# A change to a kernel

A Trainium2 kernel in raw Bass. Each change is traced through the code before it is run; then its result is given, and at the end why.

## The inputs

From the reference program:

~~~python
D_MODEL = 1024
BATCH = 1
SEQ = 512
DEPTH = 1
GRID_W = 64
CTX_LEN = 256
N_ADA = 6
DIFF_HEADS = 8
DIFF_DH = 64
Q_W = 2 * DIFF_HEADS * DIFF_DH
K_W = 2 * DIFF_HEADS * DIFF_DH
V_W = DIFF_HEADS * 2 * DIFF_DH
ATTN_OUT = V_W
Q_BLK = 128
ROPE_BASE = 10000.0
SGU_CHUNK = 128
SGU_GROUPS = 8
SGU_W = 1024
SGU_GROUP_W = SGU_W // SGU_GROUPS
Z_W = 2 * SGU_W
GATE_W = 2 * D_MODEL
IN_W = Q_W + K_W + V_W + Z_W + GATE_W
PEER_HEADS = 8
PEER_N_KEYS = 128
PEER_N_EXPERTS = PEER_N_KEYS * PEER_N_KEYS
PEER_TOPK = 16
PEER_PK_DIM = 128
PEER_Q_DIM = 2 * PEER_PK_DIM
PEER_BLK = 128
RMS_EPS = 1e-6
DEPTH_2 = 2
N_MIXERS = 2
RWKV_HEAD = 64
RWKV_HEADS = D_MODEL // RWKV_HEAD
DECAY_LORA = 64
AAA_LORA = 64
MV_LORA = 32
GATE_LORA = 160
GN_EPS = 64e-5
N_RWKV_BRANCHES = 6
ATT_HEADS = 16
QK_HEAD = 64
V_HEAD = 64
Q_LORA = 256
KV_LORA = 128
IDX_HEADS = 8
IDX_DIM = 64
TOPK_MAX = 256
Q_BLOCK = 128
DSA_IN = Q_LORA + KV_LORA + IDX_DIM + IDX_HEADS
REL_BUCKETS = 32
REL_MAX_DIST = 128
def setup_inputs(seed=0):
    out = dict(first_inputs(seed))
    for name, value in second_inputs(seed + 1).items():
        if name != "x":
            out[name + "_2"] = value
    return out
def setup_inputs(seed=0):
    import zlib
    import numpy as np
    out = dict(_drawn_inputs(seed))
    spreads = {}
    factors = {'g_pre_mix': 4.968,
     'g_post_mix': 6.045,
     'g_post_ffn': 8.0,
     'b_gate': 8.0,
     'lambda_q1': 4.087,
     'lambda_q2': 8.0,
     'lambda_k2': 3.921,
     'subln_g': 7.364,
     'sgu_ln_g': 7.849,
     'sgu_ln_b': 7.892,
     'sgu_b': 7.763,
     'rwkv_w1_2': 5.348,
     'rwkv_w2_2': 5.242,
     'rwkv_a0_2': 5.475,
     'rwkv_k_k_2': 8.0,
     'rwkv_k_a_2': 5.014,
     'rwkv_lnx_g_2': 8.0,
     'rwkv_lnx_b_2': 8.0,
     'dsa_q_norm_g_2': 8.0,
     'dsa_kv_norm_g_2': 8.0,
     'dsa_kidx_g_2': 8.0,
     'dsa_kidx_b_2': 8.0,
     'ffn_conv_b_2': 5.959}
    for name, (base, spread) in spreads.items():
        noise = np.random.default_rng([zlib.crc32(name.encode()), seed]).standard_normal(out[name].shape)
        drawn = base * np.exp(spread * noise) if base else spread * noise
        out[name] = __import__('jax').numpy.asarray(drawn.astype(out[name].dtype))
    for name, factor in factors.items():
        out[name] = (out[name] * factor).astype(out[name].dtype)
    return out
~~~

## The kernel

This version passes the check below. Parts that the changes do not touch are left out, as marked.

~~~python
from contextlib import ExitStack, contextmanager
import numpy as np
import concourse.bass as bass
from concourse import mybir
F32 = mybir.dt.float32
F32R = mybir.dt.float32r
U32 = mybir.dt.uint32
ALU = mybir.AluOpType
ACT = mybir.ActivationFunctionType
AX = mybir.AxisListType
P = 128
D = 1024
T = 512
CTX = 256
KD = D // P
TT = T // P
W = 512
HEADS = 16
DH = 64
LK = T + CTX
# ... lines 21 to 34 left out
        first = min([SEM_BASE, *(sem.num for sem in also)])
        nc.all_engine_barrier(sems_to_clear=range(first, SEM_BASE + len(names)))
def gather_semaphores(nc, ctx, table, slots):
    first = GATHER_BASE[table]
    return [ctx.enter_context(nc.semaphore(f"{table}{n}_rows_loaded", num=first + n)) for n in range(slots)]
class Steps:
    def __init__(self, eng, sem):
        self.eng, self.sem, self.n = eng, sem, 0
    def __call__(self, ins, wait=True):
        ins.then_inc(self.sem, 1)
# ... lines 45 to 49 left out
def tensors(nc, ctx):
    def sb(name, shape, dt=F32):
        return ctx.enter_context(nc.sbuf_tensor(name, shape, dt, allow_name_mangling=True))
    def ps(name, shape, dt=F32):
        return ctx.enter_context(nc.psum_tensor(name, shape, dt, allow_name_mangling=True))
    return sb, ps
def root_reciprocal(pool, steps, out, src, eps, mhalf):
    steps(pool.tensor_scalar(out, src, eps, None, ALU.add))
    return pool.tensor_tensor(out, out, mhalf, ALU.pow)
def over_partitions(row):
    return row.to_broadcast([P, row.shape[1]])
# ... lines 61 to 67 left out
def split_pair(nc, ctx, name, tokens=T):
    sb, _ = tensors(nc, ctx)
    return tuple(sb(f"{name}_{part}", [P, KD, tokens], F32R) for part in ("hi", "lo"))
def split_lo(dve, split, i, acc, hi_done, copied):
    cols = slice(i * P, (i + 1) * P)
    dve.wait_ge(hi_done, i + 1)
    dve.tensor_tensor(split[1][:, :, cols], acc[:, i % 2], split[0][:, :, cols].bitcast(F32), ALU.subtract).then_inc(copied, 1)
def diff_attention(nc, d, split, kept, kept_loaded):
    VH = 8
# ... lines 77 to 88 stand in the diff
        q, k, ident = kept
        keys_kept, queries_kept = kept_loaded
        hold = sb("at_hold", [P, (TT + KT) * D + P])
        v = sb("at_v", [P, KT, D])
        qT = sb("at_qT", [P, KD, T])
# ... lines 94 to 111 stand in the diff
                return q[:, i], qT[:, :, i * P:(i + 1) * P]
# ... lines 113 to 132 stand in the diff
                for n, (what, i) in enumerate(order):
                    if (what, i) == ("q", 0):
                        pe.wait_ge(queries_kept, 16)
                    if n >= 2:
# ... lines 137 to 192 stand in the diff
                    act.activation(tile_of(what, i)[1], turned_out(n), ACT.Copy,
# ... lines 194 to 221 stand in the diff
                for n in range(1, len(order), 2):
                    what, i = order[n]
                    dve.wait_ge(turned, n + 1)
                    if what == "q":
# ... lines 226 to 232 stand in the diff
                step.wait()
                dve.sem_inc(lam_summed, 1)
# ... lines 235 to 241 stand in the diff
                    step(dve.scalar_tensor_tensor(rs[:, 1, m:m + 1], rs[:, 1, m:m + 1], lam[:, 5:6], st[:, m, 2:3],
                                                  ALU.mult, ALU.mult))
                    if m >= 2:
# ... lines 245 to 281 stand in the diff
    U, V, GA, GS, Y = 3 * D, 4 * D, 5 * D, 6 * D, 0
    first_col = [V, V + W, U, U + W, D, D + W, 2 * D, 2 * D + W, 0, W, GA, GA + W, GS, GS + W, Y, Y + W]
    KV, Q = (4, 5, 6, 7), (8, 9)
    tiles = [6 if b in KV else 4 for b in range(NB)]
    before = [sum(tiles[:b]) for b in range(NB + 1)]
    bank_at = [before[b] + (2 + G if b > 4 else 0) + (2 * TT if b > Q[-1] else 0) for b in range(NB)]
    SUM = bank_at[4] + tiles[4]
    MIX, TURN = SUM + 2, bank_at[Q[-1]] + tiles[Q[-1]]
# ... lines 290 to 292 left out
    with phase(nc, "r0_loaded", "r1_loaded", "r2_loaded", "r3_loaded", "r4_loaded", "r5_loaded", "r6_loaded", "r7_loaded",
               "s0_stored", "s1_stored", "s2_stored", "s3_stored", "s4_stored", "s5_stored", "s6_stored", "s7_stored",
               "small_loaded", "w_hi", "w_lo", "slice_used", "unit_done", "gelu_done", "averaged", "rooted", "v_done", "mixed",
               "gated", "turned", "hi_done", "lo_done", "copied", "ga_done", "gs_done", "rotated", "c_loaded", "silu_done",
               "x0_loaded", "x1_loaded", "x2_loaded", "x3_loaded", "x4_loaded", "x5_loaded",
               "a0_loaded", "a1_loaded", "a2_loaded", "a3_loaded", "a0_begun", "a1_begun", "a2_begun", "a3_begun", "squared", "row_rooted", "row_scaled", "row_turned", "row_out",
               "silu_room", "fold_done", "mod_summed", "mod_out", "mod_turned", "mod_added", "h_hi", "h_full", "h_lo",
               "m0_loaded", "m1_loaded", "m2_loaded", "m3_loaded", "added_up", "late_summed", "late_row", "late_stored",
               "pool_steps", "dve_steps") as (
            r0_loaded, r1_loaded, r2_loaded, r3_loaded, r4_loaded, r5_loaded, r6_loaded, r7_loaded,
            s0_stored, s1_stored, s2_stored, s3_stored, s4_stored, s5_stored, s6_stored, s7_stored,
            small_loaded, w_hi, w_lo, slice_used, unit_done, gelu_done, averaged, rooted, v_done, mixed,
            gated, turned, hi_done, lo_done, copied, ga_done, gs_done, rotated, c_loaded, silu_done,
            x0_loaded, x1_loaded, x2_loaded, x3_loaded, x4_loaded, x5_loaded,
            a0_loaded, a1_loaded, a2_loaded, a3_loaded, a0_begun, a1_begun, a2_begun, a3_begun, squared, row_rooted, row_scaled, row_turned, row_out,
            silu_room, fold_done, mod_summed, mod_out, mod_turned, mod_added, h_hi, h_full, h_lo,
            m0_loaded, m1_loaded, m2_loaded, m3_loaded, added_up, late_summed, late_row, late_stored,
            pool_steps, dve_steps), ExitStack() as ctx:
        sb, ps = tensors(nc, ctx)
# ... lines 312 to 314 left out
        with ExitStack() as own:
            early, _ = tensors(nc, own)
            total = early("ip_late", [P, 4, D])
            piece = early("ip_piece", [P, 4, D])
        s = split_pair(nc, ctx, "ip_s")
        with ExitStack() as own:
            early, _ = tensors(nc, own)
            rows = early("ip_rows", [P, XT, D])
            xT = early("ip_xT", [P, KD, LK])
        h = split_pair(nc, ctx, "ip_h", LK)
# ... lines 325 to 337 left out
        st = sb("ip_st", [P, TT, 2, 6])
        mv = sb("ip_mv", [P, TT, 2])
        rs = sb("ip_rs", [P, TT])
        mhalf = sb("ip_mhalf", [P, 1])
        ident = sb("ip_ident", [P, P])
# ... lines 343 to 352 left out
        ss = sb("ip_ss", [P, XT])
# ... lines 354 to 358 left out
        junk = stage[:, 0:2].rearrange("p a w -> p (a w)")
        gs = z[:, :, D:2 * D]
# ... lines 361 to 374 left out
        def free(eng, m):
# ... lines 376 to 382 left out
            elif TURN <= m < TURN + 2 * TT:
                eng.wait_ge(lo_done, (m - TURN) // 2 + 1)
# ... lines 385 to 395 left out
        def row_turn(i):
            return acc[:, i % 2 * 2:i % 2 * 2 + 2, :].rearrange("p b w -> p (b w)").rearrange("p (k t) -> p k t", k=KD)
# ... lines 398 to 400 left out
        with nc.Block() as block:
# ... lines 402 to 557 left out
            def _(act):
# ... lines 559 to 563 left out
                def scale_rows(n):
                    i = row_order[n]
                    act.wait_ge(row_rooted, n + 1)
                    act.activation(rows[:, i], rows[:, i], ACT.Copy, scale=rstd[:, i:i + 1]).then_inc(row_scaled, 1)
                def split_h(u, k):
                    act.activation(h[0][:, k, side(u)], xT[:, k, side(u)], ACT.Identity, bias=vec[:, k, u:u + 1],
                                   scale=gain[:, k, u:u + 1]).then_inc(h_hi, 1)
# ... lines 571 to 599 left out
                for b in range(NB):
# ... lines 601 to 618 left out
                    if b in (12, 13):
                        for t in range(TT):
                            act.wait_ge(copied, copied_before[b] + t + 1)
                            act.activation(gs[:, t, cols(b)], gs[:, t, cols(b)], ACT.Sigmoid).then_inc(gs_done, 1)
            @block.gpsimd
            def _(pool):
                steps = Steps(pool, pool_steps)
                steps(pool.memset(mhalf[:], -0.5))
                steps(pool.memset(xhalf[:], -0.5))
                for n, i in enumerate(row_order):
                    pool.wait_ge(squared, n + 1)
                    root_reciprocal(pool, steps, rstd[:, i:i + 1], ss[:, i:i + 1], 1e-6, xhalf[:, i:i + 1]).then_inc(row_rooted, 1)
                for n in range(NB * KD):
                    pool.wait_ge(w_hi, n + 1)
                    pool.tensor_tensor(wl[:, n % RING], raw[:, n % RING], wh[:, n % RING].bitcast(F32),
                                       ALU.subtract).then_inc(w_lo, 1)
                    if n == 5 * KD - 1:
                        for i in range(TT):
                            pool.wait_ge(averaged, i + 1)
                            root_reciprocal(pool, steps, rs[:, i:i + 1], mv[:, i, 1:2], 1e-5, mhalf[:]).then_inc(rooted, 1)
            @block.vector
            def _(dve):
# ... lines 641 to 672 left out
                def add_mod(first, last):
                    dve.wait_ge(mod_turned, last // 4)
# ... lines 675 to 680 left out
                    dve.wait_ge(mod_added, last // 4 - 2)
                def lower_h(u, k):
# ... lines 683 to 686 left out
                    dve.tensor_tensor(h[1][:, k, side(u)], at, h[0][:, k, side(u)].bitcast(F32), ALU.subtract).then_inc(h_lo, 1)
                dve.wait_ge(c_loaded, 64)
                dve.tensor_tensor(fold, ident[:, 0:P // 2], ident[:, P // 2:P], ALU.add).then_inc(fold_done, 1)
                for m in range(AB):
                    dve.wait_ge(mod_summed, m + 1)
                    dve.tensor_copy(modr[:, m], acc[:, 4 + m % 2, :]).then_inc(mod_out, 1)
                    if m < 3:
                        for n in (2 * m, 2 * m + 1):
                            i = row_order[n]
                            dve.wait_ge(row_turned, n + 1)
                            dve.tensor_copy(xT[:, :, i * P:(i + 1) * P], row_turn(n)).then_inc(row_out, 1)
# ... lines 698 to 708 left out
                for j in range(4 * KD):
                    k, q = divmod(j, 4)
                    dve.wait_ge(m_loaded[j % 4], 16 * (j // 4 + 1))
                    if k == 0:
                        dve.tensor_scalar(total[:, q], piece[:, j % 4], cs[:, k, 0:1], None, ALU.mult).then_inc(added_up, 1)
                    else:
                        dve.wait_ge(added_up, j - 3)
                        dve.scalar_tensor_tensor(total[:, q], piece[:, j % 4], cs[:, k, 0:1], total[:, q], ALU.mult,
                                                 ALU.add).then_inc(added_up, 1)
                dve.wait_ge(small_loaded, 112)
                for i in range(TT):
                    v = z[:, i, D:2 * D]
                    dve.wait_ge(gelu_done, TT + i + 1)
                    for half in range(2):
                        step(dve.bn_stats(st[:, i, half, :], v[:, half * W:(half + 1) * W]), wait=False)
                    step.wait()
                    dve.bn_aggr(mv[:, i, :], st[:, i].rearrange("p s c -> p (s c)")).then_inc(averaged, 1)
                for i in range(TT):
                    v = z[:, i, D:2 * D]
                    dve.wait_ge(averaged, i + 1)
                    step(dve.scalar_tensor_tensor(v, v, mv[:, i, 0:1], gv[:], ALU.subtract, ALU.mult))
                    dve.wait_ge(rooted, i + 1)
                    dve.scalar_tensor_tensor(v, v, rs[:, i:i + 1], bv[:], ALU.mult, ALU.add).then_inc(v_done, 1)
# ... lines 732 to 735 left out
                for g in range(G):
                    at = slice(g * P, (g + 1) * P)
# ... lines 738 to 744 left out
                for i in range(TT):
                    at = slice(i * P, (i + 1) * P)
                    dve.wait_ge(hi_done, i + 1)
                    dve.tensor_tensor(s[1][:, :, at], turn(i), s[0][:, :, at].bitcast(F32), ALU.subtract).then_inc(lo_done, 1)
                for b in (10, 11, 12, 13):
                    for t in range(TT):
                        dve.wait_ge(unit_done, before[b] + t + 1)
                        out = place(b, t) if b < 12 else gs[:, t, cols(b)]
                        at = (b - 10) * W
                        dve.tensor_tensor(out, bank(bank_at[b] + t), bg[:, at:at + W], ALU.add).then_inc(copied, 1)
                for b in (14, 15):
                    for t in range(TT):
                        dve.wait_ge(unit_done, before[b] + t + 1)
                        dve.wait_ge(gs_done, (b - 14) * TT + t + 1)
                        dve.tensor_tensor(place(b, t), bank(bank_at[b] + t), gs[:, t, cols(b)], ALU.mult).then_inc(copied, 1)
def mix_and_query(nc, d, x, keys_in, keys_loaded):
    CR, QB = 16, 4
    with phase(nc, "a0_loaded", "a1_loaded", "a2_loaded", "a3_loaded", "o0_loaded", "o1_loaded", "c0_loaded", "c1_loaded", "c2_loaded",
# ... lines 763 to 774 stand in the diff
        rows = sb("mq_rows", [P, 2, D])
        gt = sb("mq_gt", [P, D])
        gain = sb("mq_gain", [P, D])
        shift = sb("mq_shift", [P, D])
        junk = sb("mq_junk", [P, D])
        st = sb("mq_st", [P, TT, 4])
        mhalf = sb("mq_mhalf", [P, 1])
# ... lines 782 to 788 stand in the diff
            al = sb("mq_al", [P, KD, D], F32R)
        with ExitStack() as own:
            sb, _ = tensors(nc, own)
            ch = sb("mq_ch", [P, CR, W], F32R)
            cl = sb("mq_cl", [P, CR, W], F32R)
            araw = sb("mq_araw", [P, 4, D])
# ... lines 795 to 799 left out
        acc = ps("mq_acc", [P, 8, W])
# ... lines 801 to 819 left out
        def tok(i):
            return slice(i * P, (i + 1) * P)
        def halves(r):
            return r.rearrange("p (u w) -> p u w", u=2)
        def vec(at):
            return over_partitions(d["mod"][:, at * D:(at + 1) * D])
        with nc.Block() as block:
            @block.sync
            def _(sp):
                def load_a(k):
                    if k >= 4:
                        sp.wait_ge(a_lo, k - 3)
                    sp.dma_start(araw[:, k % 4], wa[:, k]).then_inc(a_loaded[k % 4], 16)
# ... lines 833 to 849 left out
                    sp.wait_ge(x_done, i + 1)
                    sp.dma_start(d["x1"][tok(i), :], xs[i][:]).then_inc(x_stored[i], 16)
                def store_q(n):
# ... lines 853 to 858 stand in the diff
                load_x(0)
                for k in range(4, KD):
                    load_a(k)
# ... lines 862 to 880 left out
                sp.dma_start(d["xm"], rows[:, 0]).then_inc(row_kept, 16)
# ... lines 882 to 898 left out
                for n in range(7, QB * TT):
                    store_q(n)
                    if n == 10:
                        sp.wait_ge(o_done, TT)
# ... lines 903 to 907 left out
                sp.wait_ge(row_kept, 16)
# ... lines 909 to 911 left out
            def _(pe):
                def wide(n, i, k, hi, lo, done):
                    for half in range(2):
                        at = slice(half * W, (half + 1) * W)
# ... lines 916 to 943 left out
                for k in range(KD):
                    pe.wait_ge(a_lo, k + 1)
                    wide(A[0], 0, k, ah, al, a_done)
                    wide(A[1], 1, k, ah, al, a_done)
# ... lines 948 to 992 left out
                            pe.wait_ge(out_ready, TT + t + 1)
                        query(b, t)
            @block.scalar
# ... lines 996 to 1002 stand in the diff
                def c_split(n):
                    act.wait_ge(c_loaded[n % 4], 16 * (n // 4 + 1))
                    if n < CR:
# ... lines 1006 to 1016 left out
                def square_y(i):
                    act.wait_ge(o_done, i + 1)
                    if i:
                        act.wait_ge(summed, 2 * i)
                    act.activation(halves(junk[:]), pair(O[i]), ACT.Square, scale=D ** -0.5,
                                   accum_out=st[:, i, 0:1]).then_inc(summed, 1)
                def square_x(i):
                    act.wait_ge(x_done, i + 1)
                    act.wait_ge(summed, 2 * i + 1)
                    act.activation(junk[:], xs[i][:], ACT.Square, scale=D ** -0.5, accum_out=st[:, i, 2:3]).then_inc(summed, 1)
# ... lines 1027 to 1034 left out
                    act.activation(stage[:, n % 4], query_bank(b, t), ACT.Copy).then_inc(out_ready, 1)
                act.dma_start(ident[:], d["ident"]).then_inc(vec_loaded, 16)
                act.dma_start(gt[:], vec(2)).then_inc(vec_loaded, 16)
                act.dma_start(rows[:, 0], over_partitions(d["g_post_mix"])).then_inc(vec_loaded, 16)
# ... lines 1039 to 1044 stand in the diff
                for k in range(KD):
                    o_split(k)
                copy_hi(T1[0], 0, 0)
                copy_hi(T1[1], 1, 1)
# ... lines 1049 to 1081 left out
            def _(pool):
                steps = Steps(pool, pool_steps)
                roots = 0
                def o_rest(k):
                    pool.wait_ge(o_hi, k + 1)
                    pool.tensor_tensor(ol[:, k], raw[:, k % 2], oh[:, k].bitcast(F32), ALU.subtract).then_inc(o_lo, 1)
                def c_rest(n):
                    pool.wait_ge(c_hi, n + 1)
                    pool.tensor_tensor(cl[:, n % CR], craw[:, n % 4], ch[:, n % CR].bitcast(F32), ALU.subtract).then_inc(c_lo, 1)
                def root(i, at):
# ... lines 1092 to 1094 left out
                    root_reciprocal(pool, steps, st[:, i, at + 1:at + 2], st[:, i, at:at + 1], 1e-6, mhalf[:]).then_inc(rooted, 1)
                steps(pool.memset(mhalf[:], -0.5))
# ... lines 1097 to 1117 left out
            def _(dve):
                step = Steps(dve, dve_steps)
                def combine(i):
                    c = rows[:, i % 2]
                    dve.wait_ge(a_done, i + 1)
                    dve.wait_ge(gates_loaded, 32 * (i + 1))
                    if i >= 2:
                        dve.wait_ge(turned, i - 1)
                    step(dve.tensor_tensor(halves(c), pair(A[i]), halves(gates[:, 0]), ALU.mult))
                    dve.tensor_tensor(c, c, gates[:, 1], ALU.add).then_inc(rows_ready, 1)
                    dve.wait_ge(rows_ready, i + 1)
                    dve.sem_inc(combined, 1)
                def copy_lo(n, i, j):
                    dve.wait_ge(hi_done, j + 1)
                    dve.tensor_tensor(xl[:, :, tok(i)], turn(n), xh[:, :, tok(i)].bitcast(F32), ALU.subtract).then_inc(lo_done, 1)
                def join(i):
                    r = rows[:, i % 2]
                    dve.wait_ge(rooted, 2 * i + 1)
                    dve.wait_ge(turned, TT + i - 1)
                    if i == 2:
                        dve.wait_ge(row_kept, 16)
                    dve.scalar_tensor_tensor(halves(r), pair(O[i]), st[:, i, 1:2], halves(gt[:]), ALU.mult,
                                             ALU.mult).then_inc(y_read, 1)
                    dve.wait_ge(y_read, i + 1)
                    dve.wait_ge(x_loaded[i], 16 * (1 + i // 3))
                    dve.tensor_tensor(xs[i][:], xs[i][:], r, ALU.add).then_inc(x_done, 1)
                    dve.wait_ge(x_done, i + 1)
# ... lines 1145 to 1153 stand in the diff
                combine(0)
                combine(1)
                combine(2)
                copy_lo(T1[0], 0, 0)
                copy_lo(T1[1], 1, 1)
                combine(3)
# ... lines 1160 to 1171 left out
NK = 128
HK = PH * TK
SEG = 2 * PH
LOW = -3.0e38
RB = 32
ND = T - P
# ... lines 1178 to 1188 left out
    sb, _ = tensors(nc, ctx)
# ... lines 1190 to 1196 left out
def expert_scores(nc, d, x, ut, ut_loaded, total, picked, weight, n_loaded, keyed, first):
# ... lines 1198 to 1209 left out
    with phase(nc, "u0_loaded", "u1_loaded", "u2_loaded", "u3_loaded", "u_hi", "u_lo", "h_done", "gelu_done",
               "h0_stored", "h1_stored", "h2_stored", "h3_stored",
               "row0_loaded", "row1_loaded", "row2_loaded", "row3_loaded", "small_loaded", "squared", "rooted",
# ... lines 1213 to 1222 left out
        sb, ps = tensors(nc, ctx)
        xh, xl = x
        hb = ps("ex_hb", [P, 2, T])
        with ExitStack() as own:
            sb, ps = tensors(nc, own)
            q = sb("ec_q", [P, 2, SEG, NK])
            junk = sb("ec_junk", [P, 2, NK])
            ss = sb("ec_ss", [P, TT, SEG])
            mhalf = sb("ec_mhalf", [P, SEG])
            keys = sb("ec_keys", [P, 2, NK])
            qT = sb("ec_qT", [P, SEG, P])
# ... lines 1234 to 1248 left out
            sc = ps("ec_sc", [P, SEG, NK])
        with ExitStack() as own:
            sb, ps = tensors(nc, own)
# ... lines 1252 to 1255 left out
        sb, ps = tensors(nc, ctx)
# ... lines 1257 to 1262 left out
        ident = sb("ec_ident", [P, P])
# ... lines 1264 to 1274 left out
        with nc.Block() as block:
# ... lines 1276 to 1281 left out
                def step(at, n):
                    sp.wait_ge(u_lo, at + 1)
                    load_u(at + SLOTS, n % SLOTS)
                    store(at - LATE, n - LATE)
# ... lines 1286 to 1381 left out
            def _(act):
# ... lines 1383 to 1392 left out
                def square(i):
                    act.wait_ge(loaded[i], 16)
                    for g in range(SEG):
                        if i * SEG + g >= 2:
                            act.wait_ge(squared, i * SEG + g - 1)
                        act.activation(junk[:, g % 2, :], q[:, i % 2, g, :], ACT.Square, scale=NK ** -0.5,
                                       accum_out=ss[:, i, g:g + 1]).then_inc(squared, 1)
# ... lines 1400 to 1493 left out
            def _(pool):
                steps = Steps(pool, pool_steps)
# ... lines 1496 to 1664 left out
def expert_sums(nc, d, total, picked, weight, n_loaded, keyed, ready, next_in, next_loaded, rows_stored):
    BODY = 2 * GI
    RING = 4
    HALVES = D // W
    OB = (TT - 1) * HALVES
    with phase(nc, "e0_loaded", "e1_loaded", "v0_loaded", "v1_loaded", "v_hi", "v_lo", "gated", "act_hi", "act_lo", "key_done",
# ... lines 1671 to 1675 left out
        sb, ps = tensors(nc, ctx)
# ... lines 1677 to 1681 left out
        ah = sb("es_ah", [P, RING, ND], F32R)
        al = sb("es_al", [P, RING, ND], F32R)
# ... lines 1684 to 1686 left out
        ident = sb("jn_ident", [P, P])
        junk = sb("jn_junk", [P, 2, D])
        st = sb("jn_st", [P, TT, 2])
        mhalf = sb("jn_mhalf", [P, 1])
# ... lines 1691 to 1702 left out
        e_loaded, v_loaded = (e0_loaded, e1_loaded), (v0_loaded, v1_loaded)
        with nc.Block() as block:
# ... lines 1705 to 1771 left out
            def _(act):
# ... lines 1773 to 1785 left out
                def square(i):
                    if i:
                        act.wait_ge(out_done, i)
                    else:
                        act.wait_ge(summed, NK + 1)
                    if i >= 2:
                        act.wait_ge(squared, i - 1)
                    act.activation(junk[:, i % 2], y_row(i), ACT.Square, scale=D ** -0.5, accum_out=st[:, i, 0:1]).then_inc(squared, 1)
# ... lines 1794 to 1806 left out
            def _(pool):
                steps = Steps(pool, pool_steps)
# ... lines 1809 to 1859 left out
        sb, _ = tensors(nc, own)
# ... lines 1861 to 1871 left out
def projected_ffn(nc, d, x, w, n, x_in, x_out, first, onward=None, onward_loaded=None, bias_stored=None):
# ... lines 1873 to 1877 left out
    RING = 4
# ... lines 1879 to 1882 left out
    with phase(nc, "p0_loaded", "p1_loaded", "p2_loaded", "p3_loaded", "p_hi", "p_lo", "rows_loaded", "vec_loaded", "tile_done",
# ... lines 1884 to 1893 left out
        sb, ps = tensors(nc, ctx)
# ... lines 1895 to 1898 left out
        ident = sb("pf_ident", [P, P])
        st = sb("pf_st", [P, 2, TT, 2, 6])
        mv = sb("pf_mv", [P, 2, TT, 2])
        rs = sb("pf_rs", [P, 2, TT])
        mhalf = sb("pf_mhalf", [P, 2])
# ... lines 1904 to 1906 left out
        shim = sb("pf_shim", [P, 72])
# ... lines 1908 to 1915 left out
        if onward:
            lat, kiT, wi, vec, weights = onward
            rb, hot, fb = raw[0:32, 0, 0, 0:AH], raw[0:32, 0, 1, 0:BIAS], raw[0:AH, 1, 0, 0:BIAS]
            with ExitStack() as own:
# ... lines 1920 to 1922 left out
                junk = sb("pf_junk", [P, QL])
# ... lines 1924 to 1953 left out
        with nc.Block() as block:
# ... lines 1955 to 2107 left out
            def _(act):
                def split(count, u):
# ... lines 2110 to 2125 left out
                with act.Fori(0, C // 2) as i:
                    for u in range(2):
                        act.wait_ge(h_done, i * 2 + u + 1)
                        for s in range(2):
                            act.wait_ge(up_done, i * 4 + 2 * u + s + 1)
                            ch = bass.ds(i * 2 + (u + s * C), 1)
                            act.activation(cv[:, u, s, :], up[:, u, s, :], ACT.Identity, bias=cb[:, ch],
                                           scale=cw[:, ch, 2]).then_inc(base_done, 1)
# ... lines 2134 to 2169 left out
            def _(pool):
                steps = Steps(pool, pool_steps)
# ... lines 2172 to 2280 left out
NC_ = T // RC
LOG_DECAY = -float(np.exp(-0.5))
# ... lines 2283 to 2296 left out
        sb, ps = tensors(nc, ctx)
# ... lines 2298 to 2324 left out
        kk, kn, first, c, cp, rc, nrm = (work[:, n, :] for n in range(10, 17))
# ... lines 2326 to 2564 left out
                    def step(ins, wait=True):
                        nonlocal steps
                        ins.then_inc(dve_steps, 1)
                        steps += 1
                        if wait:
                            dve.wait_ge(dve_steps, base + steps)
# ... lines 2571 to 2632 left out
        sb, ps = tensors(nc, ctx)
        bonus, gate, norm = gates
        _, ar01, bk01, vT01, mask2, lmask, emask, eye, ident, _, _ = carried
# ... lines 2636 to 2661 left out
        def out(u, first, kind):
            return pp[:, u, first:first + 2, :].rearrange("p e (i k t) -> p e i k t", i=half, k=2)[:, :, :, kind]
# ... lines 2664 to 2677 left out
        split = [(c, e, c ^ turn) for turn in range(2) for e in range(NC_) for c in range(2)]
# ... lines 2679 to 3017 left out
        sb, ps = tensors(nc, ctx)
# ... lines 3019 to 3175 left out
        sb, _ = tensors(nc, ctx)
# ... lines 3177 to 3180 left out
AH = 16
IH = 8
QL, KL = 256, 128
# ... lines 3184 to 3191 left out
        sb, ps = tensors(nc, ctx)
# ... lines 3193 to 3228 left out
    N = AH * TT
    SL = 4
    TURN, PV = 3, 4
# ... lines 3232 to 3244 left out
        sb, ps = tensors(nc, ctx)
        r = sb("ck_r", [P, 2, T])
        sc = sb("ck_sc", [P, TT, T])
        top = sb("ck_top", [P, 2, 8])
        tb = sb("sa_tb", [P, AH, T])
        ident = sb("sa_ident", [P, P])
# ... lines 3251 to 3254 left out
        st = sb("sa_st", [P, N, 2])
        rs = sb("sa_rs", [P, N])
        rows = sb("sa_rows", [P, TT, D])
# ... lines 3258 to 3365 left out
                def logits(n):
                    dve.wait_ge(s_done, n + 1)
                    dve.wait_ge(bias_ready, n + 1)
                    if n >= SL:
                        dve.wait_ge(exp_done, n - SL + 1)
                    dve.tensor_tensor_reduce(lg[:, n % SL, 0:width(n)], sp_[:, n % 4, 0:width(n)], bm[:, n % 2, 0:width(n)], 1.0,
                                             3.0e38, ALU.add, ALU.min, st[:, n, 0:1]).then_inc(logits_done, 1)
# ... lines 3373 to 3424 left out
        sb, _ = tensors(nc, ctx)
        o = {"qT": sb("so_qT", [P, KD, T]), "kT": sb("so_kT", [P, KD, T]), "v": sb("so_v", [P, TT, D]),
             "qiT": sb("so_qiT", [P, IH // 2, T]), "kiT": sb("so_kiT", [P, T]), "wi": sb("so_wi", [P, TT, IH]),
             "am": sb("so_am", [P, TT, T])}
# ... lines 3429 to 3450 left out
        sb, _ = tensors(nc, ctx)
# ... lines 3452 to 3454 left out
        first = [ctx.enter_context(nc.semaphore(f"first_{n}_loaded", num=FIRST_BASE + i)) for i, n in enumerate(("gates", "values"))]
# ... lines 3456 to 3462 left out
        sb, _ = tensors(nc, own)
# ... lines 3464 to 3493 left out
        first = first_slices(nc, late, "fo", FIRST_SPLIT)
# ... lines 3495 to 3498 left out
        first = first_slices(nc, late, "fs", 0)
# ... lines 3500 to 3510 left out
    c = {"ident": np.eye(P, dtype=f), "iota": np.tile(np.arange(P, dtype=f), (P, 1))}
# ... lines 3512 to 3580 left out
~~~

## The check

Each version is built for the chip and then run in the instruction-level simulator with its race detector on. The run must end, and the outputs must be finite and agree with the reference within bounds. A version can fail by a data race, a semaphore race, a deadlock, NaN or inf, wrong values, a read of memory that it has not written, or a refusal by the build. The simulator fills memory that was never written with NaN and refuses most reads of bytes that still belong to an earlier tile. The race detector takes semaphore waits and drains, with what follows from them, as order. Queue order serves between TensorE's matmuls and transposes, except in the row-tile case below; on another engine it does not order a compute instruction's write after an earlier compute instruction's read, whatever the distance. It also counts as data races, when nothing orders them, two engines on one PSUM bank and 32-partition quadrant, reads included; two matmuls from different row tiles of one tiling mode into one bank and quadrant; and two Pool instructions in which different Q7 cores both read or both write the same 16 partitions, the cores being counted from each operand's start partition. A wait on an engine's compute instruction covers its earlier compute instructions. Most reads of SBUF or PSUM bytes last written under another tensor's name are refused, padding included.

## Change 1, to the kernel above

~~~diff
--- before.py
+++ after.py
@@ -77,12 +77,15 @@
     KT = LK // P
     SCALE = DH ** -0.5
     N = VH * TT
+    TURN, PV, SQUARE = 2, 3, 4
+    PIECES = ((0, W, LK), (1, LK - W, LK), (0, 0, W), (1, 0, LK - W))
+    SHARED = (PIECES[0], PIECES[-1])
     with phase(nc, "small_loaded", "turned", "turn_copied",
-               "lam_summed", "lam_exp", "turn_out", "v_loaded", "scores_done", "max_done", "exp_done",
+               "lam_summed", "lam_exp", "turn_out", "v_loaded", "shared_done", "scores_done", "min_done", "exp_done",
                "probs_done", "probs_turned", "probs_copied", "o_done", "o_copied", "squared", "rooted", "rows_done",
                "o_turned", "o_hi", "o_out", "pool_steps", "dve_steps") as (
             small_loaded, turned, turn_copied, lam_summed, lam_exp,
-            turn_out, v_loaded, scores_done, max_done, exp_done, probs_done, probs_turned, probs_copied,
+            turn_out, v_loaded, shared_done, scores_done, min_done, exp_done, probs_done, probs_turned, probs_copied,
             o_done, o_copied, squared, rooted, rows_done, o_turned, o_hi, o_out, pool_steps,
             dve_steps), ExitStack() as ctx:
         sb, ps = tensors(nc, ctx)
@@ -94,18 +97,18 @@
         kT = sb("at_kT", [P, KD, LK])
         lam4 = sb("at_lam4", [P, 4, DH])
         lam = sb("at_lam", [P, 8])
-        gs = sb("at_gs", [P, P])
         tmp = sb("at_tmp", [P, 2, DH])
         e = sb("at_e", [P, 2, 2, LK])
         a = sb("at_a", [P, 2, LK])
         aT = sb("at_aT", [P, 2, LK])
         st = sb("at_st", [P, N, 4])
         rs = sb("at_rs", [P, 2, N])
-        mhalf = sb("at_mhalf", [P, VH])
+        mhalf = sb("at_mhalf", [P, TT])
         o = sb("at_o", [P, TT, D])
-        ss = sb("at_ss", [P, TT, VH])
-        sc = ps("at_sc", [P, 2, 1024])
-        tr = [ps("at_tr", [P, 1024]), ps("at_ops", [P, 1024])]
+        junk = sb("at_junk", [P, P])
+        ss = sb("at_ss", [P, VH, TT])
+        sc = ps("at_sc", [P, 2, 2 * LK])
+        tr = ps("at_tr", [P, D])
         order = [("c", 0), ("c", 1), ("k", 0), ("k", 1), ("k", 2), ("k", 3), ("q", 0), ("q", 1), ("q", 2), ("q", 3)]
         def tile_of(what, i):
             if what == "q":
@@ -113,20 +116,24 @@
             j = i if what == "c" else 2 + i
             return k[:, j], kT[:, :, j * P:(j + 1) * P]
         def turned_out(n):
-            return tr[n % 2][:].rearrange("p (k t) -> p k t", k=KD)
+            return (tr[:], sc[:, 0, 0:D])[n % 2].rearrange("p (k t) -> p k t", k=KD)
+        def row_turn(i):
+            return (tr[:], sc[:, 0, 0:D], sc[:, 1, 0:D])[i % 3].rearrange("p (k t) -> p k t", k=KD)
+        def logits(n):
+            return sc[:, n % 2].rearrange("p (c k) -> p c k", c=2)
+        out = tr[:, LK:LK + P]
         with nc.Block() as block:
             @block.sync
             def _(sp):
                 sp.dma_start(lam4[:], d["lambda4"].to_broadcast([P, 4 * DH])).then_inc(small_loaded, 16)
-                sp.dma_start(gs[:], over_partitions(d["subln_g"])).then_inc(small_loaded, 16)
                 sp.dma_start(v[:], d["kv"].rearrange("(t p) n -> p t n", p=P)[:, :, D:2 * D]).then_inc(v_loaded, 16)
             @block.gpsimd
             def _(pool):
                 steps = Steps(pool, pool_steps)
                 steps(pool.memset(mhalf[:], -0.5))
-                for i in range(TT):
-                    pool.wait_ge(squared, N - TT + i + 1)
-                    root_reciprocal(pool, steps, ss[:, i], ss[:, i], 1e-6, mhalf[:]).then_inc(rooted, 1)
+                for h in range(VH):
+                    pool.wait_ge(squared, TT * (h + 1))
+                    root_reciprocal(pool, steps, ss[:, h], ss[:, h], 1e-6, mhalf[:]).then_inc(rooted, 1)
             @block.tensor
             def _(pe):
                 pe.wait_ge(keys_kept, 32)
@@ -137,56 +144,57 @@
                         pe.wait_ge((turn_copied, turn_out)[n % 2], n // 2)
                     rows = tile_of(what, i)[0]
                     for c in range(KD):
-                        mm = pe.transpose(tr[n % 2][:, c * P:(c + 1) * P], rows[:, c * P:(c + 1) * P], ident[:])
+                        mm = pe.transpose(turned_out(n)[:, c, :], rows[:, c * P:(c + 1) * P], ident[:])
                     mm.then_inc(turned, 1)
                 pe.wait_ge(turn_copied, len(order) // 2)
                 pe.wait_ge(turn_out, len(order) // 2)
-                for n in range(N + 3):
+                for n in range(N + PV):
                     if n < N:
                         h, i = divmod(n, TT)
-                        for c in range(2):
-                            if n:
-                                pe.wait_ge(exp_done, 2 * (n - 1) + c + 1)
+                        if n >= 2:
+                            pe.wait_ge(exp_done, 2 * (n - 1))
+                        for piece in PIECES:
+                            c, first, last = piece
                             rows = slice(DH * c, DH * c + DH)
-                            lhs = qT[rows, h, i * P:(i + 1) * P]
-                            pe.matmul(sc[:, c, 0:W], lhs, kT[rows, h, 0:W], start=True, stop=True)
-                            pe.matmul(sc[:, c, W:LK], lhs, kT[rows, h, W:LK], start=True,
-                                      stop=True).then_inc(scores_done, 1)
-                    if 2 <= n <= N + 1:
-                        m = n - 2
-                        pe.wait_ge(probs_done, m + 1)
-                        if m:
-                            pe.wait_ge(probs_copied, m)
-                        for c in range(KT):
-                            mm = pe.transpose(tr[0][:, c * P:(c + 1) * P], a[:, m % 2, c * P:(c + 1) * P], ident[:])
-                        mm.then_inc(probs_turned, 1)
-                    if n == 3:
+                            if piece == SHARED[1]:
+                                pe.wait_ge(shared_done, n + 1)
+                            mm = pe.matmul(logits(n)[:, c, first:last], qT[rows, h, i * P:(i + 1) * P], kT[rows, h, first:last],
+                                           start=True, stop=True)
+                            if piece == SHARED[0]:
+                                mm.then_inc(shared_done, 1)
+                        mm.then_inc(scores_done, 1)
+                    if n == PV:
                         pe.wait_ge(v_loaded, 16)
-                    if n >= 3:
-                        m = n - 3
+                    if n >= PV:
+                        m = n - PV
                         h = m // TT
                         pe.wait_ge(probs_copied, m + 1)
-                        if m >= 2:
-                            pe.wait_ge(o_copied, m - 1)
                         for c in range(KT):
-                            mm = pe.matmul(tr[1][:, (m % 2) * W:(m % 2) * W + P], aT[:, m % 2, c * P:(c + 1) * P],
-                                           v[:, c, h * P:(h + 1) * P], start=(c == 0), stop=(c == KT - 1))
+                            mm = pe.matmul(out, aT[:, m % 2, c * P:(c + 1) * P], v[:, c, h * P:(h + 1) * P], start=(c == 0),
+                                           stop=(c == KT - 1))
                         mm.then_inc(o_done, 1)
+                    if TURN <= n < N + TURN:
+                        m = n - TURN
+                        pe.wait_ge(probs_done, m + 1)
+                        for c in range(KT):
+                            if c == W // P and m:
+                                pe.wait_ge(o_copied, m)
+                            mm = pe.transpose(tr[:, c * P:(c + 1) * P], a[:, m % 2, c * P:(c + 1) * P], ident[:])
+                        mm.then_inc(probs_turned, 1)
                 pe.wait_ge(o_copied, N)
+                pe.wait_ge(rows_done, VH)
                 for i in range(TT):
-                    pe.wait_ge(rows_done, i + 1)
-                    if i >= 2:
-                        pe.wait_ge(o_out, i - 1)
+                    if i >= 3:
+                        pe.wait_ge(o_out, i - 2)
                     for c in range(KD):
-                        mm = pe.transpose(tr[i % 2][:, c * P:(c + 1) * P], o[:, i, c * P:(c + 1) * P], ident[:])
+                        mm = pe.transpose(row_turn(i)[:, c, :], o[:, i, c * P:(c + 1) * P], ident[:])
                     mm.then_inc(o_turned, 1)
             @block.scalar
             def _(act):
-                def square(m):
+                def copy_o(m):
                     h, i = divmod(m, TT)
-                    act.wait_ge(o_copied, m + 1)
-                    act.activation(q[:, i, h * P:(h + 1) * P], o[:, i, h * P:(h + 1) * P], ACT.Square, scale=P ** -0.5,
-                                   accum_out=ss[:, i, h:h + 1]).then_inc(squared, 1)
+                    act.wait_ge(o_done, m + 1)
+                    act.activation(o[:, i, h * P:(h + 1) * P], out, ACT.Copy, scale=rs[:, 0, m:m + 1]).then_inc(o_copied, 1)
                 for n in range(0, len(order), 2):
                     what, i = order[n]
                     act.wait_ge(turned, n + 1)
@@ -194,28 +202,26 @@
                                    scale=-SCALE if what == "q" else 1.0).then_inc(turn_copied, 1)
                 act.wait_ge(lam_summed, 1)
                 act.activation(lam[:, 2:4], lam[:, 0:2], ACT.Exp).then_inc(lam_exp, 1)
-                for n in range(N + 2):
-                    if n < N:
-                        if n >= 2:
-                            act.wait_ge(probs_done, n - 1)
-                        for c in range(2):
-                            act.wait_ge(max_done, 2 * n + c + 1)
-                            act.activation(e[:, n % 2, c], sc[:, c, 0:LK], ACT.Exp, bias=st[:, n, c:c + 1], scale=-1.0,
-                                           accum_out=st[:, n, 2 + c:3 + c]).then_inc(exp_done, 1)
-                    if n >= 2:
-                        m = n - 2
+                for n in range(N + PV):
+                    if n >= PV:
+                        m = n - PV
                         act.wait_ge(probs_turned, m + 1)
                         if m >= 2:
                             act.wait_ge(o_done, m - 1)
-                        act.activation(aT[:, m % 2], tr[0][:, 0:LK], ACT.Copy).then_inc(probs_copied, 1)
-                    if n >= 6:
-                        square(n - 6)
-                for m in range(N - 4, N):
-                    square(m)
+                        act.activation(aT[:, m % 2], tr[:, 0:LK], ACT.Copy).then_inc(probs_copied, 1)
+                    if 1 <= n <= N:
+                        m = n - 1
+                        act.wait_ge(min_done, m + 1)
+                        if m >= 2:
+                            act.wait_ge(probs_done, m - 1)
+                        for c in range(2):
+                            act.activation(e[:, m % 2, c], logits(m)[:, c, :], ACT.Exp, bias=st[:, m, c:c + 1], scale=-1.0,
+                                           accum_out=st[:, m, 2 + c:3 + c]).then_inc(exp_done, 1)
+                    if n >= PV:
+                        copy_o(n - PV)
                 for i in range(TT):
                     act.wait_ge(o_turned, i + 1)
-                    act.activation(split[0][:, :, i * P:(i + 1) * P], tr[i % 2][:].rearrange("p (k t) -> p k t", k=KD),
-                                   ACT.Copy).then_inc(o_hi, 1)
+                    act.activation(split[0][:, :, i * P:(i + 1) * P], row_turn(i), ACT.Copy).then_inc(o_hi, 1)
             @block.vector
             def _(dve):
                 step = Steps(dve, dve_steps)
@@ -226,7 +232,7 @@
                         dve.tensor_scalar(tile_of(what, i)[1], turned_out(n), -SCALE, None, ALU.mult).then_inc(turn_out, 1)
                     else:
                         dve.tensor_copy(tile_of(what, i)[1], turned_out(n)).then_inc(turn_out, 1)
-                dve.wait_ge(small_loaded, 32)
+                dve.wait_ge(small_loaded, 16)
                 for c in range(2):
                     step(dve.tensor_tensor_reduce(tmp[:, c], lam4[:, 2 * c], lam4[:, 2 * c + 1], 1.0, 0.0,
                                                   ALU.mult, ALU.add, lam[:, c:c + 1]), wait=False)
@@ -235,7 +241,6 @@
                 dve.wait_ge(lam_exp, 1)
                 step(dve.tensor_tensor(lam[:, 4:5], lam[:, 3:4], lam[:, 2:3], ALU.subtract))
                 step(dve.tensor_scalar(lam[:, 5:6], lam[:, 4:5], -0.2, None, ALU.add))
-                step(dve.tensor_scalar(gs[:], gs[:], 0.8, None, ALU.mult))
                 def combine(m):
                     dve.wait_ge(exp_done, 2 * m + 2)
                     step(dve.reciprocal(rs[:, :, m], st[:, m, 2:4]))
@@ -245,37 +250,40 @@
                         dve.wait_ge(probs_turned, m - 1)
                     dve.scalar_tensor_tensor(a[:, m % 2], e[:, m % 2, 1], rs[:, 1, m:m + 1], e[:, m % 2, 0], ALU.mult,
                                              ALU.add).then_inc(probs_done, 1)
-                def copy_o(m):
+                def square(m):
                     h, i = divmod(m, TT)
-                    dve.wait_ge(o_done, m + 1)
-                    dve.tensor_scalar(o[:, i, h * P:(h + 1) * P], tr[1][:, (m % 2) * W:(m % 2) * W + P],
-                                      rs[:, 0, m:m + 1], None, ALU.mult).then_inc(o_copied, 1)
+                    rows = o[:, i, h * P:(h + 1) * P]
+                    dve.wait_ge(o_copied, m + 1)
+                    if m:
+                        dve.wait_ge(squared, m)
+                    dve.tensor_tensor_reduce(junk[:], rows, rows, 1.0 / P, 0.0, ALU.mult, ALU.add,
+                                             ss[:, h, i:i + 1]).then_inc(squared, 1)
+                def scale_rows(h):
+                    rows = o[:, :, h * P:(h + 1) * P]
+                    dve.wait_ge(rooted, h + 1)
+                    dve.scalar_tensor_tensor(rows, rows, 0.8, ss[:, h].unsqueeze(2).to_broadcast([P, TT, P]), ALU.mult,
+                                             ALU.mult).then_inc(rows_done, 1)
+                scaled = 0
                 for n in range(N):
-                    for c in range(2):
-                        dve.wait_ge(scores_done, 2 * n + c + 1)
-                        dve.tensor_reduce(st[:, n, c:c + 1], sc[:, c, 0:LK], AX.X, ALU.min).then_inc(max_done, 1)
+                    dve.wait_ge(scores_done, n + 1)
+                    dve.tensor_reduce(st[:, n, 0:2], logits(n), AX.X, ALU.min).then_inc(min_done, 1)
                     if n:
                         combine(n - 1)
-                    if n >= 4:
-                        copy_o(n - 4)
-                def rest(i):
+                    if n >= SQUARE:
+                        square(n - SQUARE)
+                    if n >= SQUARE + TT + 2 and (n - SQUARE - 2) % TT == 0:
+                        scale_rows(scaled)
+                        scaled += 1
+                combine(N - 1)
+                for m in range(N - SQUARE, N):
+                    square(m)
+                for h in range(scaled, VH):
+                    scale_rows(h)
+                for i in range(TT):
                     at = slice(i * P, (i + 1) * P)
                     dve.wait_ge(o_hi, i + 1)
-                    dve.tensor_tensor(split[1][:, :, at], tr[i % 2][:].rearrange("p (k t) -> p k t", k=KD),
-                                      split[0][:, :, at].bitcast(F32), ALU.subtract).then_inc(o_out, 1)
-                combine(N - 1)
-                for m in range(N - 4, N):
-                    copy_o(m)
-                dve.wait_ge(o_copied, N)
-                for i in range(TT):
-                    dve.wait_ge(rooted, i + 1)
-                    for h in range(VH):
-                        rows = o[:, i, h * P:(h + 1) * P]
-                        ins = dve.scalar_tensor_tensor(rows, rows, ss[:, i, h:h + 1], gs[:], ALU.mult, ALU.mult)
-                    ins.then_inc(rows_done, 1)
-                    if i:
-                        rest(i - 1)
-                rest(TT - 1)
+                    dve.tensor_tensor(split[1][:, :, at], row_turn(i), split[0][:, :, at].bitcast(F32),
+                                      ALU.subtract).then_inc(o_out, 1)
 def input_products(nc, d, kept, kept_loaded):
     RING, NB, G = 8, 16, 8
     XT, AB, LP = LK // P, 4, 4
@@ -763,12 +771,12 @@
                "c3_loaded", "a_hi", "a_lo", "o_hi", "o_lo", "c_hi", "c_lo", "gates_loaded", "x0_loaded", "x1_loaded", "x2_loaded",
                "vec_loaded", "a_done", "o_done", "c_used", "c_done", "combined", "rows_ready", "turned", "hi_done", "lo_done",
                "summed", "rooted", "y_read", "x_done", "x0_stored", "x1_stored", "x2_stored", "x3_stored", "out_ready", "q0_stored", "q1_stored", "q2_stored", "q3_stored",
-               "row_kept", "pool_steps", "dve_steps") as (
+               "row_kept", "sub_loaded", "pool_steps", "dve_steps") as (
             a0_loaded, a1_loaded, a2_loaded, a3_loaded, o0_loaded, o1_loaded, c0_loaded, c1_loaded, c2_loaded,
             c3_loaded, a_hi, a_lo, o_hi, o_lo, c_hi, c_lo, gates_loaded, x0_loaded, x1_loaded, x2_loaded,
             vec_loaded, a_done, o_done, c_used, c_done, combined, rows_ready, turned, hi_done, lo_done,
             summed, rooted, y_read, x_done, x0_stored, x1_stored, x2_stored, x3_stored, out_ready, q0_stored, q1_stored, q2_stored, q3_stored,
-            row_kept, pool_steps, dve_steps), ExitStack() as ctx:
+            row_kept, sub_loaded, pool_steps, dve_steps), ExitStack() as ctx:
         sb, ps = tensors(nc, ctx)
         xh, xl = x
         xr = sb("mq_x", [P, D])
@@ -782,7 +790,8 @@
         ident = sb("mq_ident", [P, P])
         gates = sb("mq_gates", [P, 2, D])
         raw = sb("mq_raw", [P, 2, D])
-        shim = sb("mq_shim", [P, 104])
+        shim = sb("mq_shim", [P, 102])
+        sub = sb("mq_sub", [P, 2])
         with ExitStack() as own:
             sb, _ = tensors(nc, own)
             ah = sb("mq_ah", [P, KD, D], F32R)
@@ -853,6 +862,7 @@
                     b, t = divmod(n, TT)
                     sp.wait_ge(out_ready, n + 1)
                     sp.dma_start(d["qp"][tok(t), b * W:(b + 1) * W], stage[:, n % 4]).then_inc(q_stored[n % 4], 16)
+                sp.dma_start(sub[:, 0:1], d["subln_g"].rearrange("o p -> p o")).then_inc(sub_loaded, 16)
                 for k in range(4):
                     load_a(k)
                 load_gates(0)
@@ -996,7 +1006,7 @@
             def _(act):
                 def a_split(k):
                     act.wait_ge(a_loaded[k % 4], 16 * (k // 4 + 1))
-                    act.activation(ah[:, k], araw[:, k % 4], ACT.Copy).then_inc(a_hi, 1)
+                    act.activation(ah[:, k], araw[:, k % 4], ACT.Copy, scale=sub[:, 0:1]).then_inc(a_hi, 1)
                 def o_split(k):
                     act.wait_ge(o_loaded[k % 2], 16 * (k // 2 + 1))
                     act.activation(oh[:, k], raw[:, k % 2], ACT.Copy).then_inc(o_hi, 1)
@@ -1039,6 +1049,7 @@
                 act.dma_start(rows[:, 1], over_partitions(d["g_pre_ffn"])).then_inc(vec_loaded, 16)
                 act.dma_start(shift[:], vec(3)).then_inc(vec_loaded, 16)
                 act.dma_start(gain[:], vec(4)).then_inc(vec_loaded, 16)
+                act.wait_ge(sub_loaded, 16)
                 for k in range(KD):
                     a_split(k)
                 act.wait_ge(a_lo, KD)
@@ -1145,9 +1156,11 @@
                     dve.wait_ge(rooted, 2 * i + 2)
                     step(dve.scalar_tensor_tensor(r, xs[i][:], st[:, i, 3:4], gain[:], ALU.mult, ALU.mult))
                     dve.tensor_tensor(r, r, shift[:], ALU.add).then_inc(rows_ready, 1)
+                dve.wait_ge(sub_loaded, 16)
                 for k in range(KD):
                     dve.wait_ge(a_hi, k + 1)
-                    dve.tensor_tensor(al[:, k], araw[:, k % 4], ah[:, k].bitcast(F32), ALU.subtract).then_inc(a_lo, 1)
+                    dve.scalar_tensor_tensor(al[:, k], araw[:, k % 4], sub[:, 0:1], ah[:, k].bitcast(F32), ALU.mult,
+                                             ALU.subtract).then_inc(a_lo, 1)
                 dve.wait_ge(vec_loaded, 96)
                 step(dve.tensor_tensor(gt[:], gt[:], rows[:, 0], ALU.mult), wait=False)
                 step(dve.scalar_tensor_tensor(gain[:], gain[:], 1.0, rows[:, 1], ALU.add, ALU.mult))
~~~

### Trace

1. Hunks in order.
 - Attention head: constants TURN=2, PV=3, SQUARE=4, PIECES; semaphore `shared_done` added, `max_done` becomes `min_done`.
 - Tensors: `gs` goes, `junk` comes, `mhalf` is [P,4], `ss` is [P,VH,TT], `sc` is [P,2,1536], `tr` is [P,1024].
 - Helpers `turned_out`, `row_turn`, `logits`, `out`. The `gs` load goes.
 - Pool: one root per head.
 - PE: four score pieces, then PV, then the probability turn.
 - ACT: exps, `aT` copy and `copy_o`. DVE: min, combine, square, `scale_rows`, split rest.
 - mix_and_query: `sub_loaded`, `sub` [P,2], `shim` 104→102, a DMA of `subln_g`, and a scaled split of `araw`.

2. PSUM layout. `sc` takes 2×1536×4 = 12288 bytes, six banks; `tr` takes two; the total is eight. `logits(n)` owns banks 0-2 (n even) or 3-5 (n odd). With columns c*768+key, the pieces are: (0,512,768) bank 1; (1,256,768) columns 1024-1536, bank 2; (0,0,512) bank 0; (1,0,256) columns 768-1024, bank 1. No matmul crosses a bank.

3. Do c=0 (rows 0-63) and c=1 (rows 64-127) collide in bank 1? These are different row tiles, where queue order does not serve. The first piece carries `mm.then_inc(shared_done, 1)`, and the last is preceded by `pe.wait_ge(shared_done, n + 1)`. At n=0 the wait is 1, at n=31 it is 32, with one increment per n. Ordered. The last piece's start flag clears written-bits over bank 1; the Trainium skill's PSUM page says bits are cleared, not data, and nothing accumulates there, so the first piece's values stay.

4. Reuse of a score half. At n=2 PE waits `exp_done` 2, both exps of pair 0; at n=31 it waits 60, through pair 29. Each exp waited `min_done`, so the DVE read is over too. At n=0 banks 0-1 held odd input turns, and `turn_out` 5 is waited. Half 1 has no earlier user in this phase. ACT on pair m and DVE on pair m+1 use different banks.

5. `tr`: columns 0-511 in bank 6, 512-767 in bank 7, and `out` at 768-895, also bank 7. Can `out`, the turn and the copies meet there?
 - n=2: turn 0 writes columns 0-767; the earlier even turns were drained by `turn_copied` 5.
 - n=3: PV 0 waits `probs_copied` 1, so ACT has left both banks, then writes `out`. Turn 1 writes bank 6 for c=0..3; at c=4 it waits `o_copied` 1, which is ACT's read of `out`.
 - n=20: PV 17 waits `probs_copied` 18; turn 18 waits `o_copied` 18.
 - n=34: PV 31 waits 32; the turn range ended at n=33.
 The `out` group of six matmuls is contiguous on PE, so no transpose resets its bits midway. ACT's next read of `tr` waits `probs_turned`. No conflict.

6. Deadlock. ACT trip n does copy n-3, exp n-1, `copy_o(n-3)`. At n=10, copy 7 needs turn 7, issued at PE trip 9, which needs `probs_done` 8, DVE trip 8. Exp 9 needs min 9 from scores 9, before PE trip 10. `copy_o(7)` needs PV 7 at PE trip 10, which needs only copy 7, exp 8 and earlier. The turn at PE trip 10 then needs `o_copied` 8, supplied by that copy. DVE trip 10: combine(9) needs exp 9 and `probs_turned` 8, both available. `square(6)` needs `o_copied` 7, done at ACT trip 9. `scale_rows(0)` needs `rooted` 1, Pool needs `squared` 4, and seven exist. No cycle at this trip, and the last PE trip 34 waits only on ACT trip 34's first copy.

7. SBUF buffers. `aT[:, m % 2]` is rewritten after `o_done` m-1, freeing pair m-2. `e` is rewritten after `probs_done` m-1. `a` is rewritten after `probs_turned` m-1. `copy_o` reads `rs[:, 0, m]`, written before `probs_done`, which PE waits before the `probs_turned` that ACT waits. `junk` has write after write, closed by `dve.wait_ge(squared, m)`.

8. `scale_rows` overwrites `o` in place after DVE reads of it. Queue order would not cover that, but `rooted` h+1 follows Pool's wait for `squared` 4(h+1), so all four reads are complete. In the loop n=10,14,...,30 gives heads 0-5; heads 6 and 7 follow the last squares. `rows_done` reaches 8, the value PE waits.

9. Final turns. Rows 0,1,2 use `tr`, banks 0-1 and banks 3-4; row 3 returns to `tr` after `o_out` 1. PE first waits `o_copied` 32, and ACT's earlier exps are covered by it. DVE reads row i after `o_hi` i+1, so ACT is already elsewhere.

10. Values. Squares use 1.0/P in place of scale P**-0.5, the same mean. The 0.8 sits in `scale_rows`. Does moving `subln_g` to weight rows preserve the product? Attention column h*128+p becomes chunk h, partition p of the split, and chunk k of `araw` multiplies chunk k, so row p is scaled by `subln_g[p]`. The definition of `wa` is left out; the matmul pairing requires that partition order. ACT makes hi from `araw*sub`; DVE forms `araw*sub - hi`. Both agree.

11. New memory. `sub[:, 0:1]` is filled by an SP DMA of 128 elements; ACT and DVE both wait `sub_loaded` 16 before reading it. `sub[:, 1]` is never read. `shim` loses 8 bytes and `sub` adds 8, so later tensors keep their offsets if the allocation is unpadded; the allocator's padding is not visible. `small_loaded` now gets one DMA, and the wait is 16. The name lists match their tuples in order.

12. Operand legality. A `Copy` with a [P,1] pointer scale already occurs in `scale_rows(n)` of input_products. The PSUM source of `copy_o` is on ACT. The minimum is one PSUM input of [P,2,768] into [P,2]. `scalar_tensor_tensor` takes an immediate and a step-0 second tensor, with both SBUF inputs starting at partition 0. The square has two SBUF inputs in the same quadrant.

13. Weighing. The riskiest new access is the shared middle bank written from two row tiles; `pe.wait_ge(shared_done, n + 1)` closes it. Next is `out` beside the turned probabilities, closed by the `o_copied` wait at c=4. What remains uncertain is padding around `sub` and the one-element-per-partition DMA. The forecast is that the check is passed.

Verdict before the run: it passes the check (chance of passing: 82 in 100).

### Result

The version passed the check. It also gave the right result on a Trainium2 chip.

## Why change 1 passed

A near version failed with a data race:

~~~text
PsumBankConflict: PSUM bank conflict (core 0): DVE READ(at_sc_4046) and the earlier PE WRITE(at_sc_4046) both use PSUM bank 1, partitions 0-31, and nothing orders them: the earlier instruction is PE instruction #1957 and engine DVE is only synchronized with PE instructions through #1956.
Prior Instruction I-4187 :  PE Matmult out=[dt.float32@at_sc_4046_set+768:[[3072, 128], [1, 256]]] in=[dt.float32@at_kT_4034_set:[[6144, 64], [1, 256]], dt.float32@at_qT_4033_set+128:[[4096, 64], [1, 128]]] start_tensor_calc=True stop_tensor_calc=True tile_size=(64, 128) tile_position=(0, 0) 
[cut]
~~~

From that version to this one (the hunks that bear on the fault; 6 others are left out):

~~~diff
--- before.py
+++ after.py
@@ -78,12 +78,13 @@
     SCALE = DH ** -0.5
     N = VH * TT
-    TURN, PV, COPY, SQUARE = 2, 3, 4, 6
-    PIECES = (((0, W), (W, LK)), ((0, LK - W), (LK - W, LK)))
+    TURN, PV, SQUARE = 2, 3, 4
+    PIECES = ((0, W, LK), (1, LK - W, LK), (0, 0, W), (1, 0, LK - W))
+    SHARED = (PIECES[0], PIECES[-1])
     with phase(nc, "small_loaded", "turned", "turn_copied",
-               "lam_summed", "lam_exp", "turn_out", "v_loaded", "scores_done", "min_done", "exp_done",
+               "lam_summed", "lam_exp", "turn_out", "v_loaded", "shared_done", "scores_done", "min_done", "exp_done",
                "probs_done", "probs_turned", "probs_copied", "o_done", "o_copied", "squared", "rooted", "rows_done",
                "o_turned", "o_hi", "o_out", "pool_steps", "dve_steps") as (
             small_loaded, turned, turn_copied, lam_summed, lam_exp,
-            turn_out, v_loaded, scores_done, min_done, exp_done, probs_done, probs_turned, probs_copied,
+            turn_out, v_loaded, shared_done, scores_done, min_done, exp_done, probs_done, probs_turned, probs_copied,
             o_done, o_copied, squared, rooted, rows_done, o_turned, o_hi, o_out, pool_steps,
             dve_steps), ExitStack() as ctx:
@@ -119,7 +121,6 @@
             return (tr[:], sc[:, 0, 0:D], sc[:, 1, 0:D])[i % 3].rearrange("p (k t) -> p k t", k=KD)
         def logits(n):
-            return sc[:, :, n % 2 * LK:n % 2 * LK + LK]
-        def out(m):
-            return tr[:, LK + m % 2 * P:LK + m % 2 * P + P]
+            return sc[:, n % 2].rearrange("p (c k) -> p c k", c=2)
+        out = tr[:, LK:LK + P]
         with nc.Block() as block:
             @block.sync
@@ -153,18 +154,14 @@
                         if n >= 2:
                             pe.wait_ge(exp_done, 2 * (n - 1))
-                        for first, last in PIECES[n % 2]:
-                            for c in range(2):
-                                rows = slice(DH * c, DH * c + DH)
-                                mm = pe.matmul(logits(n)[:, c, first:last], qT[rows, h, i * P:(i + 1) * P],
-                                               kT[rows, h, first:last], start=True, stop=True)
+                        for piece in PIECES:
+                            c, first, last = piece
+                            rows = slice(DH * c, DH * c + DH)
+                            if piece == SHARED[1]:
+                                pe.wait_ge(shared_done, n + 1)
+                            mm = pe.matmul(logits(n)[:, c, first:last], qT[rows, h, i * P:(i + 1) * P], kT[rows, h, first:last],
+                                           start=True, stop=True)
+                            if piece == SHARED[0]:
+                                mm.then_inc(shared_done, 1)
                         mm.then_inc(scores_done, 1)
-                    if TURN <= n < N + TURN:
-                        m = n - TURN
-                        pe.wait_ge(probs_done, m + 1)
-                        if m:
-                            pe.wait_ge(probs_copied, m)
-                        for c in range(KT):
-                            mm = pe.transpose(tr[:, c * P:(c + 1) * P], a[:, m % 2, c * P:(c + 1) * P], ident[:])
-                        mm.then_inc(probs_turned, 1)
                     if n == PV:
                         pe.wait_ge(v_loaded, 16)
~~~

The likeliest break is PSUM bank 1. In the near version, `return sc[:, :, n % 2 * LK:n % 2 * LK + LK]` placed an even pair's c=0 logits in columns 0-767 and an odd pair's in 768-1535, so the two pairs met in bank 1 (columns 512-1023).

Its message fits pair 1 exactly. The write at `+768` of 256 columns, with `qT` at `+128` (h=0, i=1), is the first piece of `((0, LK - W), (LK - W, LK))`. PE #1957 follows the #1956 that DVE had synchronized with, so the DVE read is likely pair 0's min reduce. `exp_done` is waited only from n=2, and it guards pair n-2, not pair n-1.

Now `return sc[:, n % 2].rearrange("p (c k) -> p c k", c=2)` gives each pair three banks of its own: 0-2 or 3-5. The PE and DVE then work on different banks while a pair is reduced.

The new layout moves the sharing inside a pair. Columns 512-767 (c=0, rows 0-63) and 768-1023 (c=1, rows 64-127) share bank 1, or bank 4 for an odd pair, from different row tiles. The check's text says queue order does not serve there, and the Trainium skill's PSUM page calls such writes a collision. `pe.wait_ge(shared_done, n + 1)` orders them. A version without that wait: not run.

The trace in hindsight. Steps 2, 3 and 4 decided it: they place the pairs in separate banks, order the two row tiles through `shared_done`, and recount the reuse waits (2 at n=2, 60 at n=31). Step 5 closes the other shared bank, where `out` sits beside the turned probabilities.

Step 10 rested on the left-out definition of `wa`, and step 11 on allocator padding that is not printed. The passing run settles the first for this build and shows that the padding does no harm in it; it also settles the one-element-per-partition load of `sub` that step 13 left open. The right result on the chip supports the values independently of the simulator.

To carry over. When double-buffered PSUM regions are not a whole number of banks, map each buffer's columns to banks and find which engines are active on a shared bank. If sharing is moved inside one buffer between row tiles of one tiling mode that write one bank and quadrant, look for a semaphore wait or an explicit drain between those matmuls.
